# A change to a kernel

A Trainium2 kernel in Tile for eight cores. Each change is traced through the code before it is run; then its result is given, and at the end why.

## The inputs

From the reference program:

~~~python
D_MODEL = 1024
BATCH = 1
SEQ = 512
DEPTH = 2
N_MIXERS = 4
EPS = 1e-6
D_FF = 2816
REL_BUCKETS = 32
REL_MAX_DIST = 2048
REL_HEADS = 8
A_HEADS = 8
A_HEAD_DIM = D_MODEL // A_HEADS
IDX_HEADS = 8
IDX_DIM = 64
TOPK_MAX = 256
Q_BLOCK = 128
A_SPLITS = (D_MODEL, 2 * D_MODEL, 3 * D_MODEL,
            3 * D_MODEL + IDX_HEADS * IDX_DIM,
            3 * D_MODEL + IDX_HEADS * IDX_DIM + IDX_DIM)
A_IN = 3 * D_MODEL + IDX_HEADS * IDX_DIM + IDX_DIM + IDX_HEADS
B_CHUNK = 128
B_HALF = 3 * D_MODEL
B_GROUPS = 8
C_KERNEL = 31
D_PAIRS = ((128, 1), (512, 4), (2048, 16))
D_NGROUPS = len(D_PAIRS)
D_HEADS = 8
D_HEAD_DIM = 64
D_BLOCK = 128
D_SPAN = D_BLOCK * max(dil for _, dil in D_PAIRS)
D_IN = 3 * D_NGROUPS * D_HEADS * D_HEAD_DIM
D_OUT = D_HEADS * D_HEAD_DIM
kernel_name = "hybrid_interleaved_dsa_gmlp_conv_dilated"
_drawn_inputs = setup_float32
def setup_float32(seed: int = 0) -> dict:
    key = jax.random.key(0)
    ks = jax.random.split(key, 32)
    nrm = lambda k, shape, s: jax.random.normal(k, shape, jnp.float32) * s
    nA, nB, nC, nD = n_uses(0), n_uses(1), n_uses(2), n_uses(3)
    D = D_MODEL
    return {
        "x": nrm(ks[0], (BATCH, SEQ, D), 1.0),
        "norm_g": 1.0 + nrm(ks[1], (DEPTH, 3, D), 0.05),
        "final_g": 1.0 + nrm(ks[2], (D,), 0.05),
        "ffn_w_in": nrm(ks[3], (DEPTH, 2, D, 2 * D_FF), D ** -0.5),
        "ffn_w_out": nrm(ks[4], (DEPTH, 2, D_FF, D), D_FF ** -0.5),
        "rel_table": nrm(ks[5], (REL_BUCKETS, REL_HEADS), 0.5),
        "a_w_in": nrm(ks[6], (nA, D, A_IN), D ** -0.5),
        "a_w_out": nrm(ks[7], (nA, D, D), D ** -0.5),
        "b_w_in": nrm(ks[8], (nB, D, 2 * B_HALF), D ** -0.5),
        "b_b_in": nrm(ks[9], (nB, 2 * B_HALF), 0.02),
        "b_ln_g": 1.0 + nrm(ks[10], (nB, B_HALF), 0.05),
        "b_ln_b": nrm(ks[11], (nB, B_HALF), 0.02),
        "b_w_sp": nrm(ks[12], (nB, B_GROUPS, B_CHUNK, B_CHUNK), B_CHUNK ** -0.5),
        "b_b_sp": 1.0 + nrm(ks[13], (nB, B_GROUPS, B_CHUNK), 0.05),
        "b_w_out": nrm(ks[14], (nB, B_HALF, D), B_HALF ** -0.5),
        "c_w_pw1": nrm(ks[15], (nC, D, 2 * D), D ** -0.5),
        "c_b_pw1": nrm(ks[16], (nC, 2 * D), 0.02),
        "c_w_dw": nrm(ks[17], (nC, C_KERNEL, D), C_KERNEL ** -0.5),
        "c_b_dw": nrm(ks[18], (nC, D), 0.02),
        "c_ln_g": 1.0 + nrm(ks[19], (nC, D), 0.05),
        "c_ln_b": nrm(ks[20], (nC, D), 0.02),
        "c_w_pw2": nrm(ks[21], (nC, D, D), D ** -0.5),
        "c_b_pw2": nrm(ks[22], (nC, D), 0.02),
        "d_w_in": nrm(ks[23], (nD, D, D_IN), D ** -0.5),
        "d_w_out": nrm(ks[24], (nD, D_OUT, D), D_OUT ** -0.5),
    }
def setup_float32(seed=0):
    import zlib
    import numpy as np
    out = dict(_drawn_inputs(seed))
    spreads = {}
    factors = {'b_b_in': 3.843, 'b_ln_g': 3.371, 'b_ln_b': 8.0, 'b_b_sp': 3.186}
    for name, (base, spread) in spreads.items():
        noise = np.random.default_rng([zlib.crc32(name.encode()), seed]).standard_normal(out[name].shape)
        drawn = base * np.exp(spread * noise) if base else spread * noise
        out[name] = __import__('jax').numpy.asarray(drawn.astype(out[name].dtype))
    for name, factor in factors.items():
        out[name] = (out[name] * factor).astype(out[name].dtype)
    return out
def setup_inputs():
    return {k: jnp.asarray(v).astype(jnp.bfloat16) for k, v in setup_float32(0).items()}
~~~

## The kernel

This version passes the check below.

~~~python
import math
import ml_dtypes
import numpy as np
import concourse.bass as bass
from concourse import mybir
AF = mybir.ActivationFunctionType
ALU = mybir.AluOpType
AX = mybir.AxisListType
BF = mybir.dt.bfloat16
F32 = mybir.dt.float32
C8 = ("core_a", "core_b", "hbm")
G = [list(range(8))]
D = 1024
S = 512
T = 128
NCH = S // T
FF = 352
EPS = 1e-6
NEG = -1e30
REPL = -3e38
def input_shard_spec():
    return {
        "ffn_w_out": (None, None, C8, None),
        "rel_table": (None, C8),
        "a_w_out": (None, C8, None),
        "b_ln_g": (None, C8),
        "b_ln_b": (None, C8),
        "b_w_sp": (None, C8, None, None),
        "b_b_sp": (None, C8, None),
        "b_w_out": (None, C8, None),
        "final_g": (C8,),
    }
def _bucket(d):
    d = np.maximum(d, 0)
    df = np.maximum(d, 1).astype(np.float32)
    large = 16 + (np.log(df / np.float32(16)) / np.float32(math.log(2048 / 16)) * np.float32(16)).astype(np.int32)
    large = np.minimum(large, 31)
    return np.where(d < 16, d, large)
def _consts():
    bf = ml_dtypes.bfloat16
    ident = np.eye(128, dtype=np.float32)
    anti = ident[::-1].copy()
    r = np.arange(128)
    caus = np.where(r[None, :] <= r[:, None], 0.0, NEG).astype(np.float32)
    upper = (r[:, None] <= r[None, :]).astype(np.float32)
    y = np.arange(640)
    d = 511 - y
    oh = np.zeros((128, 640), np.float32)
    b = _bucket(d)
    for i in range(640):
        if d[i] >= 0:
            oh[b[i], i] = 1.0
        else:
            oh[32, i] = 1.0
    main = np.concatenate([ident, anti, upper, oh], axis=1).astype(bf)
    return main, caus.astype(bf)
def kernel(tc, ins, outs):
    nc = tc.nc
    out = outs[0]
    cmain, ccaus = _consts()
    c_main = nc.inline_tensor(cmain, name="c_main")
    c_caus = nc.inline_tensor(ccaus, name="c_caus")
    scr = nc.dram_tensor("bias_scr", [1, 640], BF)
    pid = nc.sync.partition_id()
    from contextlib import ExitStack
    with ExitStack() as es:
        pool = es.enter_context(tc.sbuf_pool(name="persist", bufs=1))
        wk = es.enter_context(tc.sbuf_pool(name="work", bufs=3))
        pgu = es.enter_context(tc.psum_pool(name="pgu", bufs=3))
        ppo = es.enter_context(tc.psum_pool(name="ppo", bufs=2))
        pms = es.enter_context(tc.psum_pool(name="pms", bufs=3))
        def gu_ps():
            return pgu.tile([128, 512], F32, name="gu")
        def po_ps():
            return ppo.tile([128, 4, 128], F32, name="po")
        def ms_ps():
            return pms.tile([128, 512], F32, name="ms")
        xin = pool.tile([128, NCH, D], BF, name="xin")
        consts = pool.tile([128, 1024], BF, name="consts")
        ident = consts[:, 0:128]
        anti = consts[:, 128:256]
        upper = consts[:, 256:384]
        onehot = consts[0:33, 384:1024]
        rows = pool.tile([8, 128], BF, name="rows")
        rows2 = pool.tile([16, 128], BF, name="rows2")
        ng = ins["norm_g"]
        x = ins["x"]
        nc.sync.dma_start(out=consts[:], in_=c_main[:, :])
        nc.sync.dma_start(out=xin[:, 0, :], in_=x[0, 0:128, :])
        nc.sync.dma_start(out=rows[0:8, :], in_=ng[0, 0, :].rearrange("(k p) -> k p", p=128))
        fw_in = {}
        fw_out = {}
        def load_ffn_in(l, j, splits=1):
            w = pool.tile([128, 8, 2, FF], BF, name=f"fwi{l}{j}")
            src = ins["ffn_w_in"]
            step = 8 // splits
            for s in range(splits):
                for gu in range(2):
                    nc.sync.dma_start(
                        out=w[:, s * step:(s + 1) * step, gu, :],
                        in_=src[l, j, s * step * 128:(s + 1) * step * 128, bass.ds(pid * FF + gu * 2816, FF)].rearrange("(k p) c -> p k c", p=128),
                    )
            fw_in[l, j] = w
        def load_ffn_out(l, j):
            w = pool.tile([128, 3, D], BF, name=f"fwo{l}{j}")
            src = ins["ffn_w_out"]
            nc.sync.dma_start(out=w[:, 0:2, :], in_=src[l, j, 0:256, :].rearrange("(k p) c -> p k c", p=128))
            nc.sync.dma_start(out=w[0:96, 2, :], in_=src[l, j, 256:352, :])
            fw_out[l, j] = w
        load_ffn_in(0, 0, 2)
        for c in range(1, NCH):
            nc.sync.dma_start(out=xin[:, c, :], in_=x[0, c * 128:(c + 1) * 128, :])
        load_ffn_out(0, 0)
        xown = pool.tile([128, NCH, 128], BF, name="xown")
        nc.sync.dma_start(out=xown[:], in_=x[0, :, bass.ds(pid * 128, 128)].rearrange("(c p) d -> p c d", p=128))
        for i, (l, k) in enumerate(((0, 1), (0, 2), (1, 0), (1, 1), (1, 2))):
            nc.sync.dma_start(out=rows2[i:i + 1, :], in_=ng[l, k:k + 1, bass.ds(pid * 128, 128)])
        nc.sync.dma_start(out=rows2[5:6, :], in_=ins["final_g"][:].rearrange("(k p) -> k p", p=128))
        nc.sync.dma_start(out=rows2[6:9, :], in_=ins["b_b_in"][0, bass.ds(pid * 384, 384)].rearrange("(k p) -> k p", p=128))
        nc.sync.dma_start(out=rows2[9:12, :], in_=ins["b_ln_g"][0, :].rearrange("(k p) -> k p", p=128))
        rel = pool.tile([33, 1], BF, name="rel")
        nc.sync.dma_start(out=rel[0:32, :], in_=ins["rel_table"][:, :])
        aw = ins["a_w_in"]
        wqkv = pool.tile([128, 8, 3, 128], BF, name="wqkv")
        for i in range(3):
            nc.sync.dma_start(out=wqkv[:, :, i, :], in_=aw[0, :, bass.ds(pid * 128 + i * D, 128)].rearrange("(k p) c -> p k c", p=128))
        wix = pool.tile([128, 8, 584], BF, name="wix")
        nc.sync.dma_start(out=wix[:], in_=aw[0, :, 3072:3656].rearrange("(k p) c -> p k c", p=128))
        wki2 = pool.tile([128, 8, 2, 64], BF, name="wki2")
        awo = pool.tile([128, D], BF, name="awo")
        nc.sync.dma_start(out=awo[:], in_=ins["a_w_out"][0, :, :])
        cm = pool.tile([16, 128], BF, name="cm")
        nc.sync.dma_start(out=cm[:], in_=c_caus[bass.ds(pid * 16, 16), :])
        load_ffn_in(0, 1)
        load_ffn_out(0, 1)
        load_ffn_in(1, 0)
        load_ffn_out(1, 0)
        bw = pool.tile([128, 8, 2, 384], BF, name="bw")
        for i in range(2):
            nc.sync.dma_start(out=bw[:, :, i, :], in_=ins["b_w_in"][0, :, bass.ds(pid * 384 + i * 3072, 384)].rearrange("(k p) c -> p k c", p=128))
        bwo = pool.tile([128, 3, D], BF, name="bwo")
        nc.sync.dma_start(out=bwo[:], in_=ins["b_w_out"][0, :, :].rearrange("(k p) c -> p k c", p=128))
        wsp = pool.tile([128, 128], BF, name="wsp")
        nc.sync.dma_start(out=wsp[:], in_=ins["b_w_sp"][0, 0, :, :])
        bspr = pool.tile([1, 128], BF, name="bspr")
        nc.sync.dma_start(out=bspr[:], in_=ins["b_b_sp"][0, :, :])
        bvin = pool.tile([128, 384], BF, name="bvin")
        nc.sync.dma_start(out=bvin[:], in_=ins["b_b_in"][0:1, bass.ds(pid * 384 + 3072, 384)].partition_broadcast(128))
        blnb = pool.tile([128, 384], BF, name="blnb")
        nc.sync.dma_start(out=blnb[:], in_=ins["b_ln_b"][0:1, :].partition_broadcast(128))
        load_ffn_in(1, 1)
        load_ffn_out(1, 1)
        ones = pool.tile([128, 128], BF, name="ones")
        nc.gpsimd.memset(ones[:], 1.0)
        mhalf = pool.tile([128, 128], F32, name="mhalf")
        nc.gpsimd.memset(mhalf[:], -0.5)
        epst = pool.tile([128, 1], F32, name="epst")
        nc.gpsimd.memset(epst[:], EPS)
        nc.gpsimd.memset(rel[32:33, :], NEG)
        cols = pool.tile([128, 32], F32, name="cols")
        gcol = cols
        def transp(dst_ps, src, kp):
            nc.tensor.transpose(dst_ps, src, ident[0:kp, 0:kp])
        def bf_ps(pref=None):
            t = pms.tile([128, 8, 128], BF, name="ms")
            return t
        pt = bf_ps()
        transp(pt[:, 0, 0:8], rows[0:8, :], 8)
        nc.vector.tensor_copy(gcol[:, 0:8], pt[:, 0, 0:8])
        streams = [f"c{c}" for c in range(NCH)]
        h = [None] * NCH
        def pow_half(dst, src, n, p=128):
            nc.gpsimd.tensor_tensor(dst, src, mhalf[0:p, 0:n], ALU.pow)
        xg = [None] * NCH
        R = [None] * NCH
        def block0_input(c):
            pt = bf_ps()
            for k in range(8):
                transp(pt[:, k, :], xin[:, c, k * 128:(k + 1) * 128], 128)
            t = wk.tile([128, 8, 128], BF, name="xg", bufs=6)
            nc.vector.tensor_tensor(t[:], pt[:], gcol[:, 0:8].unsqueeze(2).to_broadcast([128, 8, 128]), ALU.mult)
            sq = wk.tile([128, 8, 128], BF, name="part", bufs=4)
            ssc = wk.tile([128, 1], F32, name="ssc")
            nc.scalar.activation(sq[:].rearrange("p a b -> p (a b)"), xin[:, c, :], AF.Square, accum_out=ssc[:])
            r = rsqrt_col(ssc[:], "rcol")
            xg[c] = t
            bcast_r(c, r)
        def h_init():
            pt = bf_ps()
            for c in range(NCH):
                transp(pt[:, c, :], xown[:, c, :], 128)
            for c in range(NCH):
                t = pool.tile([128, 128], F32, name=f"h{c}")
                nc.vector.tensor_copy(t[:], pt[:, c, :])
                h[c] = t
            pt = bf_ps()
            transp(pt[:, 0, 0:12], rows2[0:12, :], 12)
            nc.vector.tensor_copy(gcol[:, 8:20], pt[:, 0, 0:12])
        def reduce_scatter(part, c):
            y = wk.tile([128, 128], BF, name="y", bufs=4)
            with tc.collective(replica_groups=G, shared_outs=[y[:]], shared_ins=[part[:]], sems=1, stream=streams[c]) as cc:
                i = cc.remote_dma_broadcast_einops(y[:], part[:], remote_sem=cc.sems[0], reduce="R p S f -> S p f", op=ALU.add)
                cc.wait_inc(cc.sems[0], i, acquire=[y[:]], acquire_for_writing=[part[:]])
            return y
        def publish(c, y, scale, gi, want_mine=False, want_col=False):
            hc = h[c]
            nc.vector.scalar_tensor_tensor(hc[:], y[:], scale, hc[:], ALU.mult, ALU.add)
            xb = wk.tile([128, 128], BF, name="xb", bufs=4)
            nc.vector.tensor_scalar(xb[:], hc[:], gcol[:, gi:gi + 1], None, ALU.mult)
            sq = wk.tile([128, 128], BF, name="sq", bufs=4)
            nc.scalar.activation(sq[:], hc[:], AF.Square)
            ps = ms_ps()
            nc.tensor.matmul(ps[0:1, 0:128], ones[:, 0:1], sq[:], start=True, stop=True)
            row = wk.tile([1, 128], BF, name="ssrow", bufs=4)
            nc.vector.tensor_copy(row[:], ps[0:1, 0:128])
            t = wk.tile([128, 8, 128], BF, name="xg", bufs=6)
            ss = wk.tile([8, 128], BF, name="ss", bufs=6)
            mine = None
            so = [t[:], ss[:]]
            if want_mine:
                mine = wk.tile([128, 8, 16], BF, name="xmine", bufs=3)
                so.append(mine[:])
            with tc.collective(replica_groups=G, shared_outs=so, sems=len(so), stream=streams[c]) as cc:
                i = cc.remote_dma_broadcast_einops(t[:], xb[:], remote_sem=cc.sems[0], repeat="R p f -> S p R f")
                cc.wait_inc(cc.sems[0], i, acquire=[t[:]])
                if want_mine:
                    i = cc.remote_dma_broadcast_einops(mine[:], xb[:], remote_sem=cc.sems[2], rearrange="R p (S t) -> S p R t")
                    cc.wait_inc(cc.sems[2], i, acquire=[mine[:]])
                i = cc.remote_dma_broadcast_einops(ss[:], row[:], remote_sem=cc.sems[1], repeat="R p f -> S (R p) f")
                cc.wait_inc(cc.sems[1], i, acquire=[ss[:]])
            xg[c] = t
            return ss, mine
        def rsqrt_col(src, tag):
            ms = wk.tile([128, 1], F32, name="msc")
            nc.vector.tensor_scalar(ms[:], src, 1.0 / D, EPS, ALU.mult, ALU.add)
            r = wk.tile([128, 1], F32, name=tag, bufs=5)
            pow_half(r[:], ms[:], 1)
            return r
        def bcast_r(c, r):
            rb = wk.tile([128, 1], BF, name="rbf")
            nc.vector.tensor_copy(rb[:], r[:])
            ps = ms_ps()
            nc.tensor.matmul(ps[:, 0:128], rb[:].to_broadcast([128, 128]), ident, start=True, stop=True)
            rr = wk.tile([128, 128], F32, name="R", bufs=6)
            nc.scalar.activation(rr[:], ps[:, 0:128], AF.Copy)
            R[c] = rr
        def rms_col(c, ss, tag="rcol"):
            ps = ms_ps()
            nc.tensor.matmul(ps[:, 0:1], ss[:], ones[0:8, 0:1], start=True, stop=True)
            return rsqrt_col(ps[:, 0:1], tag)
        def rms_bcast(c, ss):
            r = rms_col(c, ss)
            bcast_r(c, r)
            return r
        WID = (128, 128, 96)
        def ffn_in(l, j, c):
            w = fw_in[l, j]
            hid = wk.tile([128, 3, 128], BF, name="hid", bufs=3)
            for m in range(3):
                n = WID[m]
                ps = gu_ps()
                for gu in range(2):
                    for k in range(8):
                        nc.tensor.matmul(ps[0:n, gu * 128:(gu + 1) * 128], w[:, k, gu, m * 128:m * 128 + n], xg[c][:, k, :], start=(k == 0), stop=(k == 7))
                gub = wk.tile([128, 2, 128], BF, name="gub", bufs=4)
                nc.vector.tensor_tensor(gub[0:n], ps[0:n, 0:256].rearrange("p (a f) -> p a f", a=2), R[c][0:n, :].unsqueeze(1).to_broadcast([n, 2, 128]), ALU.mult)
                sl = wk.tile([128, 128], BF, name="sl", bufs=4)
                nc.scalar.activation(sl[0:n], gub[0:n, 0, :], AF.Silu)
                nc.vector.tensor_tensor(hid[0:n, m, :], sl[0:n], gub[0:n, 1, :], ALU.mult)
            return hid
        def proj_out(hid, wfn, kk, c):
            part = wk.tile([128, 8, 128], BF, name="part", bufs=4)
            for half in range(2):
                po = po_ps()
                for n in range(4):
                    nn = half * 4 + n
                    for m, kp in enumerate(kk):
                        nc.tensor.matmul(po[:, n, :], wfn(m, kp, nn), hid(m, kp), start=(m == 0), stop=(m == len(kk) - 1))
                if half == 0:
                    nc.scalar.activation(part[:, 0:4, :], po[:], AF.Copy)
                else:
                    nc.vector.tensor_copy(part[:, 4:8, :], po[:])
            return reduce_scatter(part, c)
        def ffn_out(l, j, c, hid):
            w = fw_out[l, j]
            return proj_out(lambda m, kp: hid[0:kp, m, :], lambda m, kp, nn: w[0:kp, m, nn * 128:(nn + 1) * 128], WID, c)
        for c in range(NCH):
            block0_input(c)
        h_init()
        prev = None
        ssA = [None] * NCH
        mineA = [None] * NCH
        def fin0(c, hid):
            y = ffn_out(0, 0, c, hid)
            ssA[c], mineA[c] = publish(c, y, 0.5, 8, want_mine=(c > 0))
        for c in range(NCH):
            hid = ffn_in(0, 0, c)
            if prev is not None:
                fin0(*prev)
            prev = (c, hid)
        relb = ms_ps()
        nc.tensor.matmul(relb[0:1, 0:512], rel[:], onehot[:, 0:512], start=True, stop=True)
        relb2 = ms_ps()
        nc.tensor.matmul(relb2[0:1, 0:128], rel[:], onehot[:, 512:640], start=True, stop=True)
        gv = pool.tile([1, 640], BF, name="gv")
        nc.vector.tensor_copy(gv[:, 0:512], relb[0:1, 0:512])
        nc.vector.tensor_copy(gv[:, 512:640], relb2[0:1, 0:128])
        nc.sync.dma_start(out=scr[:, :], in_=gv[:])
        hank = pool.tile([128, 512], BF, name="hank")
        nc.sync.dma_start(out=hank[:], in_=bass.AP(scr, 0, [[1, 128], [1, 512]]))
        for i in range(2):
            nc.gpsimd.tensor_copy(wki2[:, :, i, :], wix[:, :, 512:576])
        fin0(*prev)
        kT = pool.tile([128, S], BF, name="kT")
        kiT = pool.tile([128, S], BF, name="kiT")
        vv = pool.tile([128, NCH, 128], BF, name="vv")
        qT = [None] * NCH
        QS = 128 ** -0.5
        def a_in(c):
            rcol = rms_bcast(c, ssA[c])
            cs = slice(c * 128, (c + 1) * 128)
            ps = gu_ps()
            for i in range(2):
                for k in range(8):
                    nc.tensor.matmul(ps[:, i * 128:(i + 1) * 128], wqkv[:, k, i, :], xg[c][:, k, :], start=(k == 0), stop=(k == 7))
            q = pool.tile([128, 128], BF, name=f"qT{c}")
            nc.vector.scalar_tensor_tensor(q[:], ps[:, 0:128], QS, R[c][:], ALU.mult, ALU.mult)
            nc.vector.tensor_tensor(kT[:, cs], ps[:, 128:256], R[c][:], ALU.mult)
            qT[c] = q
            ps = gu_ps()
            for k in range(8):
                nc.tensor.matmul(ps[:, 0:128], wki2[:, k, :, :].rearrange("p a b -> p (a b)"), xg[c][:, k, :], start=(k == 0), stop=(k == 7))
            for k in range(8):
                nc.tensor.matmul(ps[:, 128:256], xg[c][:, k, :], wqkv[:, k, 2, :], start=(k == 0), stop=(k == 7))
            nc.vector.tensor_tensor(kiT[:, cs], ps[:, 0:128], R[c][:], ALU.mult)
            nc.scalar.activation(vv[:, c, :], ps[:, 128:256], AF.Copy, scale=rcol[:])
        masks = [None] * NCH
        def topk(chunks):
            nr = 16 * len(chunks)
            n = (chunks[-1] + 1) * 128
            if len(chunks) == 1:
                xm = mineA[chunks[0]]
            else:
                xm = wk.tile([128, 8, nr], BF, name="xmb", bufs=1)
                for i, c in enumerate(chunks):
                    nc.gpsimd.tensor_copy(xm[:, :, i * 16:(i + 1) * 16], mineA[c][:])
            ps = ms_ps()
            for t in range(4):
                for k in range(8):
                    nc.tensor.matmul(ps[:, t * nr:(t + 1) * nr], wix[:, k, t * 128:(t + 1) * 128], xm[:, k, :], start=(k == 0), stop=(k == 7))
            qi = wk.tile([128, 4, nr], BF, name=f"qi{nr}", bufs=1)
            nc.vector.tensor_copy(qi[:], ps[:, 0:4 * nr].rearrange("p (a b) -> p a b", a=4))
            ps = ms_ps()
            for k in range(8):
                nc.tensor.matmul(ps[0:nr, 0:8], xm[:, k, :], wix[:, k, 576:584], start=(k == 0), stop=(k == 7))
            wi = wk.tile([nr, 8], F32, name=f"wi{nr}", bufs=1)
            nc.vector.tensor_copy(wi[:], ps[0:nr, 0:8])
            acc = wk.tile([nr, n], F32, name=f"acc{nr}", bufs=1)
            nc.gpsimd.memset(acc[:], 0.0)
            for i, c in enumerate(chunks):
                if c < chunks[-1]:
                    raise_to = (c + 1) * 128
                    nc.gpsimd.memset(acc[0:(i + 1) * 16, raise_to:n], NEG)
            cmt = cmb[len(chunks)]
            for i, c in enumerate(chunks):
                pass
            nc.gpsimd.tensor_tensor(acc[:], acc[:], cmt[:, 0:n], ALU.add)
            for hh in range(8):
                b = 64 * (hh % 2)
                ps = ms_ps()
                nc.tensor.matmul(ps[0:nr, 0:n], qi[b:b + 64, hh // 2, :], kiT[b:b + 64, 0:n], start=True, stop=True)
                rl = wk.tile([nr, n], F32, name=f"rl{nr}", bufs=2)
                nc.scalar.activation(rl[:], ps[0:nr, 0:n], AF.Relu)
                nc.vector.scalar_tensor_tensor(acc[:], rl[:], wi[:, hh:hh + 1], acc[:], ALU.mult, ALU.add)
            m8 = wk.tile([nr, 8], F32, name=f"m8{nr}", bufs=2)
            for i in range(16):
                nc.vector.max(out=m8[:], in_=acc[:])
                nc.vector.match_replace(out=acc[:], in_to_replace=m8[:], in_values=acc[:], imm_value=REPL)
            mk = wk.tile([nr, n], BF, name=f"mk{nr}", bufs=1)
            nc.vector.tensor_scalar(mk[:], acc[:], -2e38, NEG, ALU.is_gt, ALU.mult)
            for i, c in enumerate(chunks):
                nn = (c + 1) * 128
                mt = pool.tile([128, nn], BF, name=f"mask{c}")
                with tc.collective(replica_groups=G, shared_outs=[mt[:]], sems=1, stream=streams[c]) as cc:
                    inc = cc.remote_dma_broadcast_einops(mt[:], mk[i * 16:(i + 1) * 16, 0:nn], remote_sem=cc.sems[0], repeat="R p f -> S (R p) f")
                    cc.wait_inc(cc.sems[0], inc, acquire=[mt[:]])
                masks[c] = mt
        cmb = {}
        cm1 = pool.tile([16, 256], F32, name="cm1")
        nc.gpsimd.memset(cm1[:], 0.0)
        nc.gpsimd.tensor_copy(cm1[:, 128:256], cm[:])
        cm2 = pool.tile([32, 512], F32, name="cm2")
        nc.gpsimd.memset(cm2[:], 0.0)
        nc.gpsimd.tensor_copy(cm2[0:16, 256:384], cm[:])
        cm32 = pool.tile([32, 128], BF, name="cm32")
        nc.sync.dma_start(out=cm32[16:32, :], in_=c_caus[bass.ds(pid * 16, 16), :])
        nc.gpsimd.memset(cm32[0:16, :], 0.0)
        nc.gpsimd.tensor_copy(cm2[:, 384:512], cm32[:])
        cmb[1] = cm1
        cmb[2] = cm2
        def attn(c):
            n = (c + 1) * 128
            ps = gu_ps()
            nc.tensor.matmul(ps[:, 0:n], qT[c][:], kT[:, 0:n], start=True, stop=False)
            nc.tensor.matmul(ps[:, 0:n], anti, hank[:, 512 - n:512], start=False, stop=(c == 0))
            if c > 0:
                nc.tensor.matmul(ps[:, 0:n], ident, masks[c][:], start=False, stop=True)
            nm = wk.tile([128, 1], F32, name="nm")
            nc.vector.tensor_reduce(nm[:], ps[:, 0:n], AX.X, ALU.max, negate=True)
            p = wk.tile([128, n], BF, name=f"p{c}", bufs=1)
            l = wk.tile([128, 1], F32, name="l")
            nc.scalar.activation(p[:], ps[:, 0:n], AF.Exp, bias=nm[:], accum_out=l[:])
            rl = wk.tile([128, 1], F32, name="rl")
            nc.vector.reciprocal(rl[:], l[:])
            nc.vector.tensor_scalar(p[:], p[:], rl[:], None, ALU.mult)
            pt = bf_ps()
            for b in range(c + 1):
                transp(pt[:, b, :], p[:, b * 128:(b + 1) * 128], 128)
            pT = wk.tile([128, c + 1, 128], BF, name=f"pT{c}", bufs=1)
            nc.scalar.activation(pT[:], pt[:, 0:c + 1, :], AF.Copy)
            ps = gu_ps()
            for b in range(c + 1):
                nc.tensor.matmul(ps[:, 0:128], vv[:, b, :], pT[:, b, :], start=(b == 0), stop=(b == c))
            oT = wk.tile([128, 128], BF, name="oT")
            nc.vector.tensor_copy(oT[:], ps[:, 0:128])
            y = proj_out(lambda m, kp: oT[:], lambda m, kp, nn: awo[:, nn * 128:(nn + 1) * 128], (128,), c)
            return publish(c, y, 1.0, 9)[0]
        ss1 = [None] * NCH
        a_in(0)
        ss1[0] = attn(0)
        a_in(1)
        topk([1])
        a_in(2)
        a_in(3)
        topk([2, 3])
        ss1[1] = attn(1)
        ss1[2] = attn(2)
        ss1[3] = attn(3)
        def ffn_block(l, j, ss, gi, want=False):
            res = [None] * NCH
            prev = None
            def fin(c, hid):
                y = ffn_out(l, j, c, hid)
                res[c] = publish(c, y, 0.5, gi)[0]
            for c in range(NCH):
                rms_bcast(c, ss[c])
                hid = ffn_in(l, j, c)
                if prev is not None:
                    fin(*prev)
                prev = (c, hid)
            fin(*prev)
            return res
        ss2 = ffn_block(0, 1, ss1, 10)
        ss3 = ffn_block(1, 0, ss2, 11)
        wt_ps = bf_ps()
        transp(wt_ps[:, 0, :], wsp[:], 128)
        wspT = pool.tile([128, 128], BF, name="wspT")
        nc.vector.tensor_tensor(wspT[:], wt_ps[:, 0, :], upper, ALU.mult)
        cb = pool.tile([128, 3, 128], F32, name="cb")
        ps = ms_ps()
        for m in range(3):
            nc.tensor.matmul(ps[:, m * 128:(m + 1) * 128], blnb[:, m * 128:(m + 1) * 128], wspT[:], start=True, stop=False)
            nc.tensor.matmul(ps[:, m * 128:(m + 1) * 128], ones[0:1, :], bspr[:], start=False, stop=True)
        nc.vector.tensor_copy(cb[:], ps[:, 0:384].rearrange("p (a b) -> p a b", a=3))
        def b_in(c, ss):
            rcol = rms_bcast(c, ss)
            ps = gu_ps()
            for k in range(8):
                nc.tensor.matmul(ps[:, 0:384], xg[c][:, k, :], bw[:, k, 1, :], start=(k == 0), stop=(k == 7))
            vt = wk.tile([128, 384], F32, name="vt", bufs=1)
            nc.vector.scalar_tensor_tensor(vt[:], ps[:, 0:384], rcol[:], bvin[:], ALU.mult, ALU.add)
            vgl = wk.tile([128, 384], F32, name="vgl", bufs=3)
            nc.scalar.activation(vgl[:], vt[:], AF.Gelu_apprx_tanh)
            st = wk.tile([128, 6], F32, name="st", bufs=4)
            nc.vector.bn_stats(st[:], vgl[:])
            sts = wk.tile([128, 8, 6], F32, name="sts", bufs=4)
            with tc.collective(replica_groups=G, shared_outs=[sts[:]], sems=1, stream=streams[c]) as cc:
                i = cc.remote_dma_broadcast_einops(sts[:], st[:], remote_sem=cc.sems[0], repeat="R p f -> S p R f")
                cc.wait_inc(cc.sems[0], i, acquire=[sts[:]])
            ut = wk.tile([128, 3, 128], BF, name="ut", bufs=4)
            ps = gu_ps()
            for m in range(3):
                for k in range(8):
                    nc.tensor.matmul(ps[:, m * 128:(m + 1) * 128], bw[:, k, 0, m * 128:(m + 1) * 128], xg[c][:, k, :], start=(k == 0), stop=(k == 7))
            uf = wk.tile([128, 3, 128], F32, name="uf", bufs=1)
            nc.vector.tensor_tensor(uf[:], ps[:, 0:384].rearrange("p (a f) -> p a f", a=3), R[c][:].unsqueeze(1).to_broadcast([128, 3, 128]), ALU.mult)
            for m in range(3):
                nc.scalar.activation(ut[:, m, :], uf[:, m, :], AF.Gelu_apprx_tanh, bias=gcol[:, 14 + m:15 + m])
            return vgl, sts, ut
        def b_out(c, vgl, sts, ut):
            mv = wk.tile([128, 2], F32, name="mv")
            nc.vector.bn_aggr(mv[:], sts[:].rearrange("p a b -> p (a b)"))
            ve = wk.tile([128, 1], F32, name="ve")
            nc.vector.tensor_scalar(ve[:], mv[:, 1:2], EPS, None, ALU.add)
            rs = wk.tile([128, 1], F32, name="rs")
            pow_half(rs[:], ve[:], 1)
            vh = wk.tile([128, 384], BF, name="vh", bufs=2)
            nc.vector.tensor_scalar(vh[:], vgl[:], mv[:, 0:1], rs[:], ALU.subtract, ALU.mult)
            ps = gu_ps()
            for m in range(3):
                nc.tensor.matmul(ps[:, m * 128:(m + 1) * 128], vh[:, m * 128:(m + 1) * 128], wspT[:], start=True, stop=True)
            yb = wk.tile([128, 3, 128], BF, name="yb", bufs=2)
            for m in range(3):
                sv = wk.tile([128, 128], F32, name="sv")
                nc.vector.scalar_tensor_tensor(sv[:], ps[:, m * 128:(m + 1) * 128], gcol[:, 17 + m:18 + m], cb[:, m, :], ALU.mult, ALU.add)
                nc.vector.tensor_tensor(yb[:, m, :], sv[:], ut[:, m, :], ALU.mult)
            y = proj_out(lambda m, kp: yb[:, m, :], lambda m, kp, nn: bwo[:, m, nn * 128:(nn + 1) * 128], (128, 128, 128), c)
            return publish(c, y, 1.0, 12)[0]
        ss4 = [None] * NCH
        prev = None
        for c in range(NCH):
            r = b_in(c, ss3[c])
            if prev is not None:
                ss4[prev[0]] = b_out(*prev)
            prev = (c,) + r
        ss4[prev[0]] = b_out(*prev)
        ss5 = ffn_block(1, 1, ss4, 13)
        for c in range(NCH):
            rcol = rms_col(c, ss5[c], tag="rfin")
            pt = bf_ps()
            for k in range(8):
                transp(pt[:, k, :], xg[c][:, k, :], 128)
            ot_t = wk.tile([128, 8, 128], BF, name="part", bufs=4)
            ot = ot_t[:].rearrange("p a b -> p (a b)")
            nc.vector.tensor_scalar(ot[:, 0:512], pt[:, 0:4, :].rearrange("p a b -> p (a b)"), rcol[:], None, ALU.mult)
            nc.scalar.activation(ot[:, 512:1024], pt[:, 4:8, :].rearrange("p a b -> p (a b)"), AF.Copy, scale=rcol[:])
            nc.sync.dma_start(out=out[0, c * 128:(c + 1) * 128, :], in_=ot)
~~~

## The check

Each version is built for the chip and then run in the instruction-level simulator with its race detector on. The run must end, and the outputs must be finite and agree with the reference within bounds. A version can fail by a data race, a semaphore race, a deadlock, NaN or inf, wrong values, a read of memory that it has not written, or a refusal by the build. The simulator fills memory that was never written with NaN and refuses most reads of bytes that still belong to an earlier tile. Tile gives a tile its slot at its first write; tiles of one tag take their slots in the order in which the code first writes them, while other ready work may be reordered; a deadlock over slots is found when the kernel is built.

## Change 1, to the kernel above

~~~diff
--- before.py
+++ after.py
@@ -41,7 +41,13 @@
     ident = np.eye(128, dtype=np.float32)
     anti = ident[::-1].copy()
     r = np.arange(128)
-    caus = np.where(r[None, :] <= r[:, None], 0.0, NEG).astype(np.float32)
+    caus = np.where(r[None, :] <= r[:, None], 0.0, NEG).astype(np.float32).reshape(8, 16, 128)
+    c1 = np.zeros((8, 2, 32, 128), np.float32)
+    c1[:, 1, 0:16, :] = caus
+    c23 = np.zeros((8, 2, 32, 256), np.float32)
+    c23[:, 1, 0:16, 0:128] = caus
+    c23[:, 1, 0:16, 128:256] = NEG
+    c23[:, 1, 16:32, 128:256] = caus
     upper = (r[:, None] <= r[None, :]).astype(np.float32)
     y = np.arange(640)
     d = 511 - y
@@ -52,14 +58,15 @@
             oh[b[i], i] = 1.0
         else:
             oh[32, i] = 1.0
-    main = np.concatenate([ident, anti, upper, oh], axis=1).astype(bf)
-    return main, caus.astype(bf)
+    main = np.concatenate([ident, anti, upper, ident * -NEG, oh], axis=1).astype(bf)
+    return main, c1.reshape(512, 128), c23.reshape(512, 256)
 def kernel(tc, ins, outs):
     nc = tc.nc
     out = outs[0]
-    cmain, ccaus = _consts()
+    cmain, cc1, cc23 = _consts()
     c_main = nc.inline_tensor(cmain, name="c_main")
-    c_caus = nc.inline_tensor(ccaus, name="c_caus")
+    c_c1 = nc.inline_tensor(cc1, name="c_c1")
+    c_c23 = nc.inline_tensor(cc23, name="c_c23")
     scr = nc.dram_tensor("bias_scr", [1, 640], BF)
     pid = nc.sync.partition_id()
     from contextlib import ExitStack
@@ -76,11 +83,12 @@
         def ms_ps():
             return pms.tile([128, 512], F32, name="ms")
         xin = pool.tile([128, NCH, D], BF, name="xin")
-        consts = pool.tile([128, 1024], BF, name="consts")
+        consts = pool.tile([128, 1152], BF, name="consts")
         ident = consts[:, 0:128]
         anti = consts[:, 128:256]
         upper = consts[:, 256:384]
-        onehot = consts[0:33, 384:1024]
+        bigid = consts[:, 384:512]
+        onehot = consts[0:33, 512:1152]
         rows = pool.tile([8, 128], BF, name="rows")
         rows2 = pool.tile([16, 128], BF, name="rows2")
         ng = ins["norm_g"]
@@ -90,27 +98,38 @@
         nc.sync.dma_start(out=rows[0:8, :], in_=ng[0, 0, :].rearrange("(k p) -> k p", p=128))
         fw_in = {}
         fw_out = {}
-        def load_ffn_in(l, j, splits=1):
+        pend = []
+        def pace(inst, n=1):
+            for _ in range(n):
+                if not pend:
+                    return
+                for d in pend.pop(0)():
+                    tc.add_manual_dep(d.ins, inst.ins.name, mybir.DependencyInfo(mybir.DependencyClass.Sync, mybir.DependencyReason.DATA), reason="load pacing")
+        def load_ffn(l, j, later=True):
             w = pool.tile([128, 8, 2, FF], BF, name=f"fwi{l}{j}")
             src = ins["ffn_w_in"]
-            step = 8 // splits
-            for s in range(splits):
-                for gu in range(2):
-                    nc.sync.dma_start(
-                        out=w[:, s * step:(s + 1) * step, gu, :],
-                        in_=src[l, j, s * step * 128:(s + 1) * step * 128, bass.ds(pid * FF + gu * 2816, FF)].rearrange("(k p) c -> p k c", p=128),
-                    )
             fw_in[l, j] = w
-        def load_ffn_out(l, j):
-            w = pool.tile([128, 3, D], BF, name=f"fwo{l}{j}")
-            src = ins["ffn_w_out"]
-            nc.sync.dma_start(out=w[:, 0:2, :], in_=src[l, j, 0:256, :].rearrange("(k p) c -> p k c", p=128))
-            nc.sync.dma_start(out=w[0:96, 2, :], in_=src[l, j, 256:352, :])
-            fw_out[l, j] = w
-        load_ffn_in(0, 0, 2)
+            wo = pool.tile([128, 3, D], BF, name=f"fwo{l}{j}")
+            fw_out[l, j] = wo
+            srco = ins["ffn_w_out"]
+            def piece_in(k):
+                return [nc.sync.dma_start(
+                    out=w[:, k, gu, :],
+                    in_=src[l, j, k * 128:(k + 1) * 128, bass.ds(pid * FF + gu * 2816, FF)]) for gu in range(2)]
+            def piece_out(m):
+                n = (128, 128, 96)[m]
+                return [nc.sync.dma_start(out=wo[0:n, m, :], in_=srco[l, j, m * 128:m * 128 + n, :])]
+            if later:
+                pend.extend([(lambda k=k: piece_in(k)) for k in range(8)] + [(lambda m=m: piece_out(m)) for m in range(3)])
+            else:
+                return piece_in, piece_out
+        pin, pout = load_ffn(0, 0, later=False)
+        for k in range(8):
+            pin(k)
         for c in range(1, NCH):
             nc.sync.dma_start(out=xin[:, c, :], in_=x[0, c * 128:(c + 1) * 128, :])
-        load_ffn_out(0, 0)
+        for m in range(3):
+            pout(m)
         xown = pool.tile([128, NCH, 128], BF, name="xown")
         nc.sync.dma_start(out=xown[:], in_=x[0, :, bass.ds(pid * 128, 128)].rearrange("(c p) d -> p c d", p=128))
         for i, (l, k) in enumerate(((0, 1), (0, 2), (1, 0), (1, 1), (1, 2))):
@@ -129,17 +148,16 @@
         wki2 = pool.tile([128, 8, 2, 64], BF, name="wki2")
         awo = pool.tile([128, D], BF, name="awo")
         nc.sync.dma_start(out=awo[:], in_=ins["a_w_out"][0, :, :])
-        cm = pool.tile([16, 128], BF, name="cm")
-        nc.sync.dma_start(out=cm[:], in_=c_caus[bass.ds(pid * 16, 16), :])
-        load_ffn_in(0, 1)
-        load_ffn_out(0, 1)
-        load_ffn_in(1, 0)
-        load_ffn_out(1, 0)
+        cm1 = pool.tile([64, 128], F32, name="cm1")
+        nc.sync.dma_start(out=cm1[:], in_=c_c1[bass.ds(pid * 64, 64), :])
+        cm2 = pool.tile([64, 256], F32, name="cm2")
+        nc.sync.dma_start(out=cm2[:], in_=c_c23[bass.ds(pid * 64, 64), :])
+        load_ffn(0, 1)
+        load_ffn(1, 0)
         bw = pool.tile([128, 8, 2, 384], BF, name="bw")
-        for i in range(2):
-            nc.sync.dma_start(out=bw[:, :, i, :], in_=ins["b_w_in"][0, :, bass.ds(pid * 384 + i * 3072, 384)].rearrange("(k p) c -> p k c", p=128))
         bwo = pool.tile([128, 3, D], BF, name="bwo")
-        nc.sync.dma_start(out=bwo[:], in_=ins["b_w_out"][0, :, :].rearrange("(k p) c -> p k c", p=128))
+        pend.extend([(lambda k=k: [nc.sync.dma_start(out=bw[:, k, i, :], in_=ins["b_w_in"][0, k * 128:(k + 1) * 128, bass.ds(pid * 384 + i * 3072, 384)]) for i in range(2)]) for k in range(8)])
+        pend.extend([(lambda m=m: [nc.sync.dma_start(out=bwo[:, m, :], in_=ins["b_w_out"][0, m * 128:(m + 1) * 128, :])]) for m in range(3)])
         wsp = pool.tile([128, 128], BF, name="wsp")
         nc.sync.dma_start(out=wsp[:], in_=ins["b_w_sp"][0, 0, :, :])
         bspr = pool.tile([1, 128], BF, name="bspr")
@@ -148,8 +166,7 @@
         nc.sync.dma_start(out=bvin[:], in_=ins["b_b_in"][0:1, bass.ds(pid * 384 + 3072, 384)].partition_broadcast(128))
         blnb = pool.tile([128, 384], BF, name="blnb")
         nc.sync.dma_start(out=blnb[:], in_=ins["b_ln_b"][0:1, :].partition_broadcast(128))
-        load_ffn_in(1, 1)
-        load_ffn_out(1, 1)
+        load_ffn(1, 1)
         ones = pool.tile([128, 128], BF, name="ones")
         nc.gpsimd.memset(ones[:], 1.0)
         mhalf = pool.tile([128, 128], F32, name="mhalf")
@@ -266,7 +283,7 @@
                 nc.vector.tensor_tensor(gub[0:n], ps[0:n, 0:256].rearrange("p (a f) -> p a f", a=2), R[c][0:n, :].unsqueeze(1).to_broadcast([n, 2, 128]), ALU.mult)
                 sl = wk.tile([128, 128], BF, name="sl", bufs=4)
                 nc.scalar.activation(sl[0:n], gub[0:n, 0, :], AF.Silu)
-                nc.vector.tensor_tensor(hid[0:n, m, :], sl[0:n], gub[0:n, 1, :], ALU.mult)
+                pace(nc.vector.tensor_tensor(hid[0:n, m, :], sl[0:n], gub[0:n, 1, :], ALU.mult))
             return hid
         def proj_out(hid, wfn, kk, c):
             part = wk.tile([128, 8, 128], BF, name="part", bufs=4)
@@ -333,78 +350,91 @@
             for k in range(8):
                 nc.tensor.matmul(ps[:, 128:256], xg[c][:, k, :], wqkv[:, k, 2, :], start=(k == 0), stop=(k == 7))
             nc.vector.tensor_tensor(kiT[:, cs], ps[:, 0:128], R[c][:], ALU.mult)
-            nc.scalar.activation(vv[:, c, :], ps[:, 128:256], AF.Copy, scale=rcol[:])
+            pace(nc.scalar.activation(vv[:, c, :], ps[:, 128:256], AF.Copy, scale=rcol[:]), 3)
         masks = [None] * NCH
         def topk(chunks):
-            nr = 16 * len(chunks)
-            n = (chunks[-1] + 1) * 128
+            nk = (chunks[-1] + 1) * 128
+            n = nk // 2
+            tg = str(n)
+            xm = wk.tile([128, 8, 32], BF, name="xmb", bufs=2)
             if len(chunks) == 1:
-                xm = mineA[chunks[0]]
-            else:
-                xm = wk.tile([128, 8, nr], BF, name="xmb", bufs=1)
-                for i, c in enumerate(chunks):
-                    nc.gpsimd.tensor_copy(xm[:, :, i * 16:(i + 1) * 16], mineA[c][:])
+                nc.gpsimd.memset(xm[:], 0.0)
+            for i, c in enumerate(chunks):
+                nc.gpsimd.tensor_copy(xm[:, :, i * 16:(i + 1) * 16], mineA[c][:])
             ps = ms_ps()
             for t in range(4):
                 for k in range(8):
-                    nc.tensor.matmul(ps[:, t * nr:(t + 1) * nr], wix[:, k, t * 128:(t + 1) * 128], xm[:, k, :], start=(k == 0), stop=(k == 7))
-            qi = wk.tile([128, 4, nr], BF, name=f"qi{nr}", bufs=1)
-            nc.vector.tensor_copy(qi[:], ps[:, 0:4 * nr].rearrange("p (a b) -> p a b", a=4))
+                    nc.tensor.matmul(ps[:, t * 32:(t + 1) * 32], wix[:, k, t * 128:(t + 1) * 128], xm[:, k, :], start=(k == 0), stop=(k == 7))
+            qi = wk.tile([128, 4, 32], BF, name="qi", bufs=2)
+            nc.vector.tensor_copy(qi[:], ps[:, 0:128].rearrange("p (a b) -> p a b", a=4))
             ps = ms_ps()
-            for k in range(8):
-                nc.tensor.matmul(ps[0:nr, 0:8], xm[:, k, :], wix[:, k, 576:584], start=(k == 0), stop=(k == 7))
-            wi = wk.tile([nr, 8], F32, name=f"wi{nr}", bufs=1)
-            nc.vector.tensor_copy(wi[:], ps[0:nr, 0:8])
-            acc = wk.tile([nr, n], F32, name=f"acc{nr}", bufs=1)
-            nc.gpsimd.memset(acc[:], 0.0)
-            for i, c in enumerate(chunks):
-                if c < chunks[-1]:
-                    raise_to = (c + 1) * 128
-                    nc.gpsimd.memset(acc[0:(i + 1) * 16, raise_to:n], NEG)
-            cmt = cmb[len(chunks)]
-            for i, c in enumerate(chunks):
-                pass
-            nc.gpsimd.tensor_tensor(acc[:], acc[:], cmt[:, 0:n], ALU.add)
-            for hh in range(8):
-                b = 64 * (hh % 2)
+            for ln in range(2):
+                for k in range(8):
+                    nc.tensor.matmul(ps[ln * 32:(ln + 1) * 32, 0:8], xm[:, k, :], wix[:, k, 576:584], start=(k == 0), stop=(k == 7))
+            wi = wk.tile([64, 8], F32, name="wi", bufs=2)
+            nc.vector.tensor_copy(wi[:], ps[0:64, 0:8])
+            cmt = cm1 if len(chunks) == 1 else cm2
+            sc = pool.tile([64, n], F32, name=f"sc{tg}")
+            per = 512 // n
+            for hb in range(8 // per):
                 ps = ms_ps()
-                nc.tensor.matmul(ps[0:nr, 0:n], qi[b:b + 64, hh // 2, :], kiT[b:b + 64, 0:n], start=True, stop=True)
-                rl = wk.tile([nr, n], F32, name=f"rl{nr}", bufs=2)
-                nc.scalar.activation(rl[:], ps[0:nr, 0:n], AF.Relu)
-                nc.vector.scalar_tensor_tensor(acc[:], rl[:], wi[:, hh:hh + 1], acc[:], ALU.mult, ALU.add)
-            m8 = wk.tile([nr, 8], F32, name=f"m8{nr}", bufs=2)
+                for u in range(per):
+                    hh = hb * per + u
+                    b = 64 * (hh % 2)
+                    for ln in range(2):
+                        nc.tensor.matmul(ps[ln * 32:(ln + 1) * 32, u * n:(u + 1) * n], qi[b:b + 64, hh // 2, :], kiT[b:b + 64, ln * n:(ln + 1) * n], start=True, stop=True)
+                rl = wk.tile([64, 512], F32, name="relu", bufs=2)
+                nc.scalar.activation(rl[:], ps[0:64, :], AF.Relu)
+                for u in range(per):
+                    hh = hb * per + u
+                    nc.vector.scalar_tensor_tensor(sc[:], rl[:, u * n:(u + 1) * n], wi[:, hh:hh + 1], (cmt if hh == 0 else sc)[:], ALU.mult, ALU.add)
+            L = wk.tile([64, 128], F32, name="topl", bufs=1)
+            wrk = wk.tile([64, n], F32, name=f"wrk{tg}", bufs=1)
             for i in range(16):
-                nc.vector.max(out=m8[:], in_=acc[:])
-                nc.vector.match_replace(out=acc[:], in_to_replace=m8[:], in_values=acc[:], imm_value=REPL)
-            mk = wk.tile([nr, n], BF, name=f"mk{nr}", bufs=1)
-            nc.vector.tensor_scalar(mk[:], acc[:], -2e38, NEG, ALU.is_gt, ALU.mult)
+                src = sc if i == 0 else wrk
+                nc.vector.max(out=L[:, i * 8:(i + 1) * 8], in_=src[:])
+                if i < 15:
+                    nc.vector.match_replace(out=wrk[:], in_to_replace=L[:, i * 8:(i + 1) * 8], in_values=src[:], imm_value=REPL)
+            Lb = wk.tile([32, 128], F32, name="toplb", bufs=1)
+            nc.vector.tensor_copy(Lb[:], L[32:64, ::-1])
+            nc.vector.tensor_tensor(Lb[:], Lb[:], L[0:32, :], ALU.max)
+            th = wk.tile([64, 1], F32, name="th", bufs=2)
+            nc.vector.tensor_reduce(th[0:32, :], Lb[:], AX.X, ALU.min)
+            nc.vector.tensor_copy(th[32:64, :], th[0:32, :])
+            gt = wk.tile([64, n], F32, name=f"gt{tg}", bufs=1)
+            eq = wk.tile([64, n], F32, name=f"eq{tg}", bufs=1)
+            cnt = wk.tile([64, 2], F32, name="cnt", bufs=2)
+            nc.vector.tensor_scalar(gt[:], sc[:], th[:], 0.0, ALU.is_gt, ALU.add, accum_out=cnt[:, 0:1])
+            nc.vector.tensor_scalar(eq[:], sc[:], th[:], 0.0, ALU.is_equal, ALU.add, accum_out=cnt[:, 1:2])
+            al = wk.tile([64, 1], F32, name="al", bufs=2)
+            c1 = wk.tile([32, 1], F32, name="c1", bufs=2)
+            nc.vector.tensor_copy(c1[:], cnt[32:64, 0:1])
+            nc.vector.tensor_tensor(c1[:], c1[:], cnt[0:32, 0:1], ALU.add)
+            nc.vector.tensor_scalar(al[0:32, :], c1[:], -1.0, 128.0, ALU.mult, ALU.add)
+            nc.vector.tensor_tensor(al[32:64, :], al[0:32, :], cnt[0:32, 1:2], ALU.subtract)
+            cum = wk.tile([64, n], F32, name=f"wrk{tg}", bufs=1)
+            nc.vector.tensor_tensor_scan(cum[:], onesf[0:64, 0:n], eq[:], 0.0, ALU.mult, ALU.add)
+            nc.vector.scalar_tensor_tensor(eq[:], cum[:], al[:], eq[:], ALU.is_le, ALU.mult)
+            mk = wk.tile([64, n], BF, name=f"mk{tg}", bufs=1)
+            nc.vector.scalar_tensor_tensor(mk[:], gt[:], -1.0, eq[:], ALU.add, ALU.add)
             for i, c in enumerate(chunks):
                 nn = (c + 1) * 128
                 mt = pool.tile([128, nn], BF, name=f"mask{c}")
-                with tc.collective(replica_groups=G, shared_outs=[mt[:]], sems=1, stream=streams[c]) as cc:
-                    inc = cc.remote_dma_broadcast_einops(mt[:], mk[i * 16:(i + 1) * 16, 0:nn], remote_sem=cc.sems[0], repeat="R p f -> S (R p) f")
-                    cc.wait_inc(cc.sems[0], inc, acquire=[mt[:]])
+                with tc.collective(replica_groups=G, shared_outs=[mt[:]], sems=2, stream=streams[c]) as cc:
+                    for ln in range(2):
+                        w = min(nn - ln * n, n)
+                        inc = cc.remote_dma_broadcast_einops(mt[:, ln * n:ln * n + w], mk[ln * 32 + i * 16:ln * 32 + (i + 1) * 16, 0:w], remote_sem=cc.sems[ln], repeat="R p f -> S (R p) f")
+                        cc.wait_inc(cc.sems[ln], inc, acquire=[mt[:, ln * n:ln * n + w]])
                 masks[c] = mt
-        cmb = {}
-        cm1 = pool.tile([16, 256], F32, name="cm1")
-        nc.gpsimd.memset(cm1[:], 0.0)
-        nc.gpsimd.tensor_copy(cm1[:, 128:256], cm[:])
-        cm2 = pool.tile([32, 512], F32, name="cm2")
-        nc.gpsimd.memset(cm2[:], 0.0)
-        nc.gpsimd.tensor_copy(cm2[0:16, 256:384], cm[:])
-        cm32 = pool.tile([32, 128], BF, name="cm32")
-        nc.sync.dma_start(out=cm32[16:32, :], in_=c_caus[bass.ds(pid * 16, 16), :])
-        nc.gpsimd.memset(cm32[0:16, :], 0.0)
-        nc.gpsimd.tensor_copy(cm2[:, 384:512], cm32[:])
-        cmb[1] = cm1
-        cmb[2] = cm2
+        onesf = pool.tile([64, 256], F32, name="onesf")
+        nc.gpsimd.memset(onesf[:], 1.0)
         def attn(c):
             n = (c + 1) * 128
             ps = gu_ps()
             nc.tensor.matmul(ps[:, 0:n], qT[c][:], kT[:, 0:n], start=True, stop=False)
             nc.tensor.matmul(ps[:, 0:n], anti, hank[:, 512 - n:512], start=False, stop=(c == 0))
             if c > 0:
-                nc.tensor.matmul(ps[:, 0:n], ident, masks[c][:], start=False, stop=True)
+                nc.tensor.matmul(ps[:, 0:n], bigid, masks[c][:], start=False, stop=True)
             nm = wk.tile([128, 1], F32, name="nm")
             nc.vector.tensor_reduce(nm[:], ps[:, 0:n], AX.X, ALU.max, negate=True)
             p = wk.tile([128, n], BF, name=f"p{c}", bufs=1)
~~~

### Trace

1. Hunks in order.
 - `_consts`: adds `c1` (512×128 f32), `c23` (512×256 f32) and a 1e30 identity; `main` grows to 512+640 = 1152 columns.
 - `consts`: gains `bigid` at 384:512; `onehot` moves to 512:1152.
 - Loads: `pend`, `pace` and `load_ffn` put later weight loads behind compute instructions by manual edges. `cm1` is [64,128], `cm2` [64,256].
 - `bw`, `bwo` and the (1,1) weights join `pend`. `ffn_in` paces 1 per `m`; `a_in` paces 3.
 - `topk`: two lanes (key halves) on partitions 0:32 and 32:64, several heads per PSUM tile, new threshold arithmetic, and a mask sent in two halves on two semaphores.
 - `attn`: mask matmul uses `bigid`.

2. Constants. Does each core get its own rows? Core `pid` takes rows 64·pid..+63: lane 0 rows are zero, lane 1 rows 32..47 hold its 16 causal rows. In `c23`, chunk 2 has causal then NEG over keys 256..511, and chunk 3 has 0 then causal. That matches `mine`, which gives tokens S*16.. to core S. `mk` is gt−1+eq, hence 0 or −1, and 1e30·(−1) is the former −1e30.

3. Pacing. Is any weight tile read before its load is written into the program? `pend` holds 11 pieces each for (0,1), (1,0), b and (1,1), 44 in all. `ffn_in(0,0)` pops 4·3 = 12, covering all of (0,1). The four `a_in` calls pop 12 (total 24), finishing (1,0) at 22. `ffn_block(0,1)` brings the total to 36, finishing b at 33. `ffn_block(1,0)` pops the last 8. Each tile is complete before its first reader, and Tile's own tracking orders the reads after the DMAs.

4. Could the pacing edges form a cycle? The call hands over the DMA object and the compute instruction's name, with reason "load pacing"; read as the DMA waiting for the compute instruction, each edge points back in program order. The paced instruction never needs the DMA it releases: the first pop in `ffn_in(0,0)` writes `fwi01`, while that call reads `fwi00`. No cycle appears in the printed lines.

5. Space, in bytes per partition. Persist: activations, constants and rows 11008, FFN weights 69632 (80640), the remaining loads through `blnb` 42656 (123296), `ones` through `cols` 928 (124224), `h`, `gv`, `hank`, `kT`, `kiT`, `vv`, `qT` 8448 (132672), `sc`, masks and `onesf` 4864 (137536), `wspT` and `cb` 1792 (139328). Work: tags through `sl` 35936, `topk` 12352 (48288), attention 6176 (54464), the b block 16544 (71008). The sum is 210336, against 224−16, about 208 KiB. It fits by about 2,500. PSUM stays at 3+2+3 = 8 banks.

6. `topk` first stages. Is `xm` fully written? For `[1]` a memset precedes the copy into columns 0:16; for `[2,3]` both halves are copied. `wi` is written by matmuls into `ps[ln * 32:(ln + 1) * 32, 0:8]`, with K = 128 and column tiles 0 and 32. The second group's start clears bits only in its own quadrant. Both groups use all rows of the array, so only the column tile differs, which is the permitted sharing of a bank.

7. Score matmuls. The old code called `ms_ps()` once per head. Now one `ps = ms_ps()` per `hb` serves `per = 512 // n` heads. With n = 128, per = 4, and `b = 64 * (hh % 2)`:
 - hb=0, u=0, hh=0: b=0, so `qi[0:64]` and `kiT[0:64]`; outputs `ps[0:32, 0:128]` and `ps[32:64, 0:128]`.
 - u=1, hh=1: b=64, so `qi[64:128]` and `kiT[64:128]`; outputs `ps[0:32, 128:256]` and `ps[32:64, 128:256]`.
 - u=2 returns to b=0 at columns 256:384; u=3 is b=64 at 384:512.
 - hb=1 repeats this for heads 4..7.
 All eight matmuls of an `hb` go to one 2 KiB bank, four from array rows 0..63 and four from rows 64..127.

8. Does anything order hh=0's writes before hh=1's? They name different columns and have no reader between them; the ACT `Relu` comes after all eight. Tile gives two TensorE instructions queue order only. The Trainium skill's page on TensorE says that matmuls in distinct row groups run concurrently, starting about 4 ns apart, while a 128-column matmul streams for some 53 ns. So the write to `ps[0:32, 0:128]` from row tile 0 is live when the write to `ps[0:32, 128:256]` from row tile 64 begins.

9. Does the differing column range, or the start flag, rescue it? The skill's PSUM page states that different row tiles cannot access the same bank at the same time, that software must separate them, and that two such writes of one tiling mode into one bank × quadrant were measured to raise `PSUM_COLLISION`, or to give silently wrong sums. Both writes here are in quadrant 0 (and, for `ln`=1, quadrant 1) of one bank; a different column is no protection. In-order completion is no protection either, because the overlap in time is the fault. For n = 256, per = 2, and every tile again pairs an even head (b=0) with an odd head (b=64).

10. Could the kernel before the change have held the same pairing? There, hh=0 and hh=1 had different `ms` tiles, hence different banks. The `cb` group mixes K=128 and K=1 into one bank, but those row ranges overlap in the array. The change itself creates the disjoint row tiles in one bank.

11. Remaining `topk` values. `L` holds the top 128 of each lane; max of `L[0:32]` with reversed `L[32:64]` keeps the top 128 of both, and its min is the 128th value, as 16×8 rounds did before. Ties: lane 0 is allowed 128−count(gt), lane 1 that less lane 0's equals; a negative `al` selects none. The two-input vector ops have both inputs at partition 0: `Lb` with `L[0:32]`, `c1` with `cnt[0:32]`, `al[0:32]` with `cnt[0:32]`. The crossings of quadrants are single-input copies or outputs.

12. Slots and sends. `cum` reuses the `wrk` tag with bufs=1 after the round-15 `max`, the last reader. Mask widths are 128+128, 256+128 and 256+256, so each `mt` is fully covered, with one semaphore per half.

13. Weighing. Constants, pacing, space, tie logic and sends hold on the printed lines. The fault is in step 7's packing: adjacent matmuls from row tiles 0 and 64 write one PSUM bank and quadrant, with nothing ordering them beyond the queue. It is met first in `topk([1])`, at heads 0 and 1. The forecast is a PSUM bank conflict reported as a data race; the remaining doubt is whether the detector separates row tiles.

Verdict before the run: it fails with a data race (chance of passing: 27 in 100).

### Result

The version failed with a data race.

~~~text
concourse.bass_interp.WorkerRaceCondition: Worker process crashed during simulation: 1 (exit code 1), 2 (exit code 1), 3 (exit code 1), 4 (exit code 1), 5 (exit code 1), 6 (exit code 1), 7 (exit code 1), 8 (exit code 1)
Worker 1 raised bass_rust.PsumBankConflict: PSUM bank conflict (core 0): PE WRITE(ms_1055) and the earlier PE WRITE(ms_1055) both use PSUM bank 7, partitions 0-31, and nothing orders them: the earlier instruction is PE instruction #968 and engine PE is only synchronized with PE instructions through #930. PSUM collision: two Tensor Engine matmuls from different row tiles (stationary operands at SBUF partitions 0 and 64, tiling mode 64x32) write the same PSUM bank quadrant (partitions 0-31 and 0-31) without ordering. The PE array runs different row tiles of one tiling mode concurrently; on trn2  [cut]
Prior Instruction I-1056 :  PE Matmult out=[dt.float32@ms_1055_set:[[512, 32], [1, 128]]] in=[dt.bfloat16@kiT_825_set:[[512, 64], [1, 128]], dt.bfloat16@qi_1033_set:[[128, 64], [1, 32]]] start_tensor_calc=True stop_tensor_calc=True tile_size=(64, 32) tile_position=(0, 0) ldweights=False  layer=timed_kernel
Current Instruction I-1058 :  PE Matmult out=[dt.float32@ms_1055_set+128:[[512, 32], [1, 128]]] in=[dt.bfloat16@kiT_825_set+32768:[[512, 64], [1, 128]], dt.bfloat16@qi_1033_set+8192:[[128, 64], [1, 32]]] start_tensor_calc=True stop_tensor_calc=True tile_size=(64, 32) tile_position=(64, 0) ldweights=False  layer=timed_kernel
Prior Instruction Traceback:
File "kernel.py", line 462, in kernel
topk([1])
File "kernel.py", line 385, in topk
nc.tensor.matmul(ps[ln * 32:(ln + 1) * 32, u * n:(u + 1) * n], qi[b:b + 64, hh // 2, :], kiT[b:b + 64, ln * n:(ln + 1) * n], start=True, stop=True)
~~~

## Trying a fix

Steps 7 to 9 found this fault: I-1056 (tile_position (0, 0), head 0) and I-1058 (tile_position (64, 0), head 1) both write `ms_1055`, bank 7, partitions 0-31. A repair must keep even and odd heads in different `ps` tiles; both loops over `u` need the same numbering.

~~~diff
--- before.py
+++ after.py
@@ -380,5 +380,5 @@
                 ps = ms_ps()
                 for u in range(per):
-                    hh = hb * per + u
+                    hh = 2 * (hb // 2 * per + u) + hb % 2
                     b = 64 * (hh % 2)
                     for ln in range(2):
@@ -387,5 +387,5 @@
                 nc.scalar.activation(rl[:], ps[0:64, :], AF.Relu)
                 for u in range(per):
-                    hh = hb * per + u
+                    hh = 2 * (hb // 2 * per + u) + hb % 2
                     nc.vector.scalar_tensor_tensor(sc[:], rl[:, u * n:(u + 1) * n], wi[:, hh:hh + 1], (cmt if hh == 0 else sc)[:], ALU.mult, ALU.add)
             L = wk.tile([64, 128], F32, name="topl", bufs=1)
~~~

With `per` = 4 the tiles hold heads 0,2,4,6 and 1,3,5,7; with `per` = 2 they hold 0,2, then 1,3, then 4,6, then 5,7. Each bank sees one row tile until `Relu` has read it. Head 0 still comes first, so `cmt` seeds `sc` once; space is unchanged. The fp32 sum order changes, which could flip a near-tie, and the threshold and mask code has not yet run. Both risks look small. Chance of passing: 83 in 100.

The patched version passed the check.

The run confirms that grouping heads by parity removes the collision, and that the threshold, mask and send code then passes the check. The patched version was not run on a chip. It cures the fault, keeping `per` heads per bank and both lanes; only the fp32 order of the head sum differs. "A repair must keep even and odd heads in different `ps` tiles" is too strong: real ordering between the row tiles would also serve. The check asks for no other change.

## Why change 1 failed

The rule comes from the skill's PSUM page: different row tiles of one tiling mode may not access one PSUM bank quadrant at the same time, whatever their columns, and software must order them.

Before the change each head had its own `ms` tile, so neighbouring heads were in different banks, and a slot returned only after `Relu` had read it.

On trn2 the fault is real too: such writes were measured to raise error 1004 at 4 or more columns.

The trace in hindsight. Steps 7 to 9 decided it.

Step 13 is false in one detail: "adjacent matmuls from row tiles 0 and 64 write one PSUM bank and quadrant". The neighbours, head 0 `ln` = 1 and head 1 `ln` = 0, write quadrants 1 and 0. The reported pair is two apart in the order of matmuls, both with `ln` = 0; the two matmuls with `ln` = 1 share quadrant 1 in the same way.

The byte sum recounts to 210336 and the piece counts to 44. The result settles the doubt whether the detector separates row tiles. The pass of the patched version supports the trace's view of pacing, space and tie logic, in the simulator only. Step 4 rested partly on the presumed direction of the manual edges.

To carry over. When a change packs several matmuls with K below 128 into one PSUM tile, list the start partition of each stationary operand per bank and quadrant. Different row tiles of one tiling mode there need ordering even when their columns are disjoint.
